# A change to a kernel

A Trainium2 kernel in raw Bass. Each change is traced through the code before it is run; then its result is given, and at the end why.

## The inputs

From the reference program:

~~~python
D_MODEL = 1024
BATCH = 1
SEQ = 512
DEPTH = 1
HEAD_DIM = 64
N_HEADS_A = 8
N_HEADS_B = 8
N_HEADS = N_HEADS_A + N_HEADS_B
D_A = N_HEADS_A * HEAD_DIM
D_B = N_HEADS_B * HEAD_DIM
D_MIX = D_A + D_B
N_IDX_HEADS = 4
IDX_DIM = 64
TOPK_MAX = 256
DIL_PATTERNS = ((128, 1), (512, 4), (2048, 16))
BLOCK = 128
N_BUCKETS = 32
MAX_DISTANCE = 128
EPS = 1e-6
SPLITS = (D_A, D_A, D_A, D_A, N_IDX_HEADS * IDX_DIM, IDX_DIM, N_IDX_HEADS, D_B, D_B, D_B, D_B)
D_IN = sum(SPLITS)
N_HEADS_2 = 8
N_KV = 2
GROUP = N_HEADS_2 // N_KV
ROT_DIM = HEAD_DIM // 4
ROPE_THETA = 500000.0
CMP_BLOCK = 32
CMP_STRIDE = 16
CMP_HIDDEN = 4 * HEAD_DIM
SEL_BLOCK = 64
SEL_TOPK = 16
WINDOW = 512
Q_BLOCK = 128
N_NSA_BRANCHES = 3
ATTN_WIDTH = N_HEADS_2 * HEAD_DIM
KV_WIDTH = N_KV * HEAD_DIM
POOL_WIDTH = 512
POOL_WINDOWS = (2, 4, 8, 16)
POOL_GROUP = POOL_WIDTH // len(POOL_WINDOWS)
D_FF = 4 * D_MODEL
IN_WIDTH = sum(IN_SIZES)
NEG_INF = -1e30
FORCE_SCORE = 1e4
_drawn_inputs = setup_inputs
def setup_inputs(seed=0):
    out = dict(first_inputs(seed))
    for name, value in second_inputs(seed + 1).items():
        if name != "x":
            out[name + "_2"] = value
    return out
def setup_inputs(seed=0):
    import zlib
    import numpy as np
    out = dict(_drawn_inputs(seed))
    spreads = {}
    factors = {'norm_gain': 5.57,
     'rel_bias': 6.114,
     'q_norm_a': 8.0,
     'k_norm_a': 8.0,
     'q_norm_b': 8.0,
     'k_norm_b': 8.0,
     'cmp_pe_k_2': 64.0,
     'cmp_pe_v_2': 64.0,
     'norm_mix_2': 8.0,
     'cmp_k_w1_2': 8.0,
     'cmp_k_w2_2': 8.0,
     'cmp_v_w1_2': 8.0,
     'cmp_v_w2_2': 8.0,
     'w_branch_attn_2': 8.0,
     'pool_scale_2': 25.301,
     'norm_mlp_2': 37.083}
    for name, (base, spread) in spreads.items():
        noise = np.random.default_rng([zlib.crc32(name.encode()), seed]).standard_normal(out[name].shape)
        drawn = base * np.exp(spread * noise) if base else spread * noise
        out[name] = __import__('jax').numpy.asarray(drawn.astype(out[name].dtype))
    for name, factor in factors.items():
        out[name] = (out[name] * factor).astype(out[name].dtype)
    return out
~~~

## The kernel

This version passes the check below. Parts that the changes do not touch are left out, as marked.

~~~python
from contextlib import ExitStack
import numpy as np
import concourse.bass as bass
from concourse import mybir
F32 = mybir.dt.float32
F32R = mybir.dt.float32r
ALU = mybir.AluOpType
ACT = mybir.ActivationFunctionType
AX = mybir.AxisListType
P = 128
S = 512
D = 1024
NT = S // P
KC = D // P
HD = 64
NH = 8
# ... lines 17 to 29 left out
Q2, KV2, KWVG, POOL, MERGE = 0, 512, 1024, 1304, 1816
GATES = 24
G2 = 2
# ... lines 33 to 35 left out
NC = (S - CMP_BLOCK) // CMP_STRIDE + 1
NCP = NC + 1
# ... lines 38 to 41 left out
V_G1, V_G2, V_G3, V_QB, V_KB, V_QA, V_KA, V_PS, V_PEK, V_PEV, V_EPS, V_EPSQ, V_END = np.cumsum(
# ... lines 43 to 46 left out
UNIT = 1024
RAW_UNITS, HI_UNITS = 5, 4
# ... lines 49 to 72 left out
    half = N_BUCKETS // 2
# ... lines 74 to 82 left out
    def cols(a, c, n, at=0, width=512):
# ... lines 84 to 94 left out
def weight_units(w):
    w1, w2 = w["w_in"], w["w_in_2"]
# ... lines 97 to 102 left out
    def nats(a, name, c, n=512):
        return [(name, u, *rows(a, c, n, u)) for u in range(4)]
# ... lines 105 to 112 stand in the diff
    return units, branch
def build(nc, w, out):
    groups = weight_groups(w)
    number = {name: n for n, (name, _) in enumerate(groups)}
    units, branch = weight_units(w)
    unit_of = {(name, k): u for u, (name, k, _, _) in enumerate(units)}
    U2 = unit_of[("kv2", 0)]
# ... lines 120 to 141 left out
    A2 = [(g, i) for g in ("kv2", "kwvg", "q2") for i in range(NT)]
    A2 += [("pool", g) for g in range(4)]
# ... lines 144 to 151 stand in the diff
    A3 = [("ff", c) for c in range(DFF // P)]
    AT = {tile: n for n, tile in enumerate(A1 + A2 + A3)}
    BRANCH = [(0, 1), (1, 1), (0, 0), (1, 0)] + [(e, n) for e in range(2, KC) for n in (1, 0)]
    branch_last = {e: max(BRANCH.index((e, 0)), BRANCH.index((e, 1))) for e in range(KC)}
# ... lines 156 to 164 stand in the diff
    T2 += [("q2", c) for c in range(2)]
    T2 += [("kcT", 0)] + [("ec", n) for n in range(2)]
    AT_STEP = {50: 0, 54: 1, 58: 2}
# ... lines 168 to 174 stand in the diff
        def sb(name, shape):
            return ctx.enter_context(nc.sbuf_tensor(name, shape, F32))
        def sem(name):
            return ctx.enter_context(nc.semaphore(name))
        bank = [ctx.enter_context(nc.psum_tensor(f"bank{b}", [P, 512], F32)) for b in range(8)]
# ... lines 180 to 188 left out
        ARENA = 28900
        arena_at = nc.sbuf_base
        arena = sb("arena", [P, ARENA])
        used = [0]
        def region(n, at=None):
# ... lines 194 to 223 left out
        used[0] = 0
        q2 = region(NT * 512)
# ... lines 226 to 233 left out
        uT_at = used[0]
        uT = region(4 * S).rearrange("p (g s) -> p g s", g=4)
        ptmp_at = used[0]
        ptmp = [region(S) for _ in range(2)]
        ga_at = used[0]
# ... lines 239 to 242 left out
        hidk_at = used[0]
# ... lines 244 to 246 left out
        kcT = region(G2 * NCP).rearrange("p (g c) -> p g c", g=G2)
        vdiag = region(G2 * 4 * HD).rearrange("p (g n) -> p g n", g=G2)
        pmT = uT
        attn = region(NT * 512).rearrange("p (i n) -> p i n", i=NT)
# ... lines 251 to 256 stand in the diff
        ecT = dup[:, 1, :, :, :, :].rearrange("p i g r d -> p (i g r d)")
        ec_of = [ec.rearrange("p (m r c) -> p m r c", r=2, c=NCP)[:, :, n, :] for n in range(2)]
# ... lines 259 to 262 left out
        xn3 = region(2 * D, 18528 + 2 * D).rearrange("p (i n) -> p i n", i=2)
        gfin = region(D, ARENA - D)
        places = {"hT": hT_at, "wring": wring_at, "arena": arena_at}
        def half(name, n, at):
            return nc.alloc_sbuf_tensor_at(name, [P, n], F32R, offset=places[at[0]] + 4 * at[1])
        h_tmp = {"h2": [qk1[:, 1, 3, m, :] for m in (0, 3)], "h3": ptmp}
        h_hi = half("h_hi", KC * S, ("hT", 0))
        h_lo = half("h_lo", KC * S, ("wring", (RAW_UNITS + HI_UNITS) * UNIT))
        h3_lo = half("h3_lo", KC * S, ("arena", 22624))
        a_hi = half("a_hi", 4 * S, ("hT", 0))
        a_lo = half("a_lo", 4 * S, ("hT", 4 * S))
        q2T_hi = half("q2T_hi", 4 * S, ("arena", q2T_at))[:, :].rearrange("p (c s) -> p c s", c=4)
        q2T_lo = half("q2T_lo", 4 * S, ("arena", 0))[:, :].rearrange("p (c s) -> p c s", c=4)
        kT2_hi = half("kT2_hi", 4 * S, ("arena", kT2_at))[:, :].rearrange("p (m s) -> p m s", m=4)
# ... lines 277 to 282 stand in the diff
        u_hi = [half(f"u_hi{n}", UNIT, ("wring", UNIT * (RAW_UNITS + n))) for n in range(HI_UNITS)]
# ... lines 284 to 345 left out
        small2_in = sem("small2_in")
        ckv_in = [sem(f"ckv_in{m}") for m in range(2)]
# ... lines 348 to 362 left out
        a_full = sem("a_full")
        a_free = sem("a_free")
        t_full = sem("t_full")
        t_free = sem("t_free")
        r_full = sem("r_full")
        r_free = sem("r_free")
# ... lines 369 to 385 left out
        side_full = sem("side_full")
        side_free = sem("side_free")
        qk2_hi_done = sem("qk2_hi_done")
        kc_hi_done = sem("kc_hi_done")
        kc_lo_done = sem("kc_lo_done")
# ... lines 391 to 393 left out
        pooled = sem("pooled")
# ... lines 395 to 412 left out
        w2o_lo_done = sem("w2o_lo_done")
# ... lines 414 to 422 stand in the diff
        w_lo_done = sem("w_lo_done")
        ff_hi_done = sem("ff_hi_done")
        ff_lo_done = sem("ff_lo_done")
        relu_done = sem("relu_done")
# ... lines 427 to 432 stand in the diff
        R_BRANCH, R_OUT2, R_FF = 2 * NT, 2 * NT + 2 * KC, 4 * NT + 2 * KC
# ... lines 434 to 454 left out
        def _(sp):
# ... lines 456 to 495 left out
            for n, (name, parts) in enumerate(groups):
# ... lines 497 to 503 left out
                if name == "wo1":
                    for u in range(U2, U2 + RAW_UNITS):
                        load_unit(u)
                    sp.wait_ge(pv_done, NS)
                    for i in range(NT):
                        sp.dma_start(x[:, i, :], w["x"][0, i * P:(i + 1) * P, :]).then_inc(x_in, 16)
                    sp.dma_start(strip0, w["consts"][:, C_STRIP:C_STRIP + S]).then_inc(strip0_in, 16)
                if name == "block2":
                    for u in range(U2 + RAW_UNITS, len(units)):
                        load_unit(u)
                        if u == U2 + 5:
                            sp.wait_ge(zeroed, 1)
# ... lines 516 to 528 stand in the diff
                    for e in range(3, KC):
                        load_branch(e)
                if name == "f1_3":
                    sp.wait_ge(xn_done, 2 * NT)
                    sp.dma_start(gfin, w["norm_final_2"].to_broadcast([P, D])).then_inc(gfin_in, 16)
            for i in range(NT):
                sp.wait_ge(y_done, i + 1)
                sp.dma_start(out[0, i * P:(i + 1) * P, :], x[:, i, :]).then_inc(out_done, 16)
            sp.wait_ge(out_done, 16 * NT)
        def unit_arrived(eng, u):
            eng.wait_ge(unit_in[u % RAW_UNITS], 16 * sum(len(units[m][3]) for m in range(u % RAW_UNITS, u + 1, RAW_UNITS)))
# ... lines 540 to 544 left out
        def _(pe):
            mm = nc.tensor.matmul
            def a_bank(tile):
                n = AT[tile]
                if n >= 2:
                    pe.wait_ge(a_free, n - 1)
                return bank[n % 2]
            def t_bank(tile):
                n = TT[tile]
                if n >= 2:
                    pe.wait_ge(t_free, n - 1)
                return bank[4 + n % 2]
            def three(b, weights, cols, act, rows, weights_first, start, stop):
                (w_high, w_low), (a_high, a_low) = weights, act
                for n, (wt, a) in enumerate(((w_high, a_high), (w_high, a_low), (w_low, a_high))):
                    lhs, rhs = wt[:, cols], a[:, rows]
                    if not weights_first:
                        lhs, rhs = rhs, lhs
                    last = mm(b, lhs, rhs, start=(start and n == 0), stop=(stop and n == 2))
                return last
            def unit(u):
                return u_hi[u % HI_UNITS], u_lo[u % RAW_UNITS]
            def nat_unit(name, k, width=512, tiles=range(NT), behind=None):
                u = unit_of[(name, k)]
                pe.wait_ge(u_lo_done, u + 1)
                for i in tiles:
                    if k == 0:
                        if name == "kb":
# ... lines 573 to 579 stand in the diff
                        last = three(bank[i][:, 0:width], unit(u), slice(c * width, (c + 1) * width), (h_hi, h_lo),
                                     slice((2 * k + c) * S + i * P, (2 * k + c) * S + (i + 1) * P), False,
                                     2 * k + c == 0, 2 * k + c == KC - 1)
                    if k == 3:
                        last.then_inc(a_full, 1)
                    elif i == tiles[-1] and NT - 1 in tiles:
                        last.then_inc(nat_used, 1)
                    if behind is not None:
                        behind(k, i)
            def t_unit(name, e, chunks=range(KC), width=P):
                u = unit_of[(name, e)]
                if chunks[0] == 0:
                    pe.wait_ge(u_lo_done, u + 1)
                    a_bank((name, e))
                for k in chunks:
                    if u == 0:
                        pe.wait_ge(h_lo_done, k + 1)
                    last = three(bank[AT[(name, e)] % 2][0:width, :], unit(u), slice(k * width, (k + 1) * width), (h_hi, h_lo),
                                 slice(k * S, (k + 1) * S), True, k == 0, k == KC - 1)
                if chunks[-1] == KC - 1:
                    last.then_inc(a_full, 1)
# ... lines 601 to 686 left out
            def mixed_transposes(o):
                pe.wait_ge(o_free, o + 1)
                b = t_bank(("mx", o))
                for i in range(NT):
                    last = nc.tensor.transpose(b[:, i * P:(i + 1) * P], qk1[:, o // 4, o % 4, OUTS, i * P:(i + 1) * P], ident)
                last.then_inc(t_full, 1)
            pe.wait_ge(t_free, TT[("qk", "qb", 3)] + 1)
            pe.wait_ge(rel_free, IDX_HEADS * (NT - 1))
            for t in range(0, NS + 4, 2):
                if t == HALF:
                    pe.wait_ge(t_free, TT[("qk", "qa", 3)] + 1)
                if t < NS:
                    if t >= 2:
                        pe.wait_ge(l_done, t)
# ... lines 701 to 721 stand in the diff
                            pe.wait_ge(r_free, r - 3)
                        for k in range(KC):
                            last = product(bank[r % 4][:, :], i, n, k)
                        last.then_inc(r_full, 1)
            h2 = lambda i: h_transposes("h2", xn2, NT, [i])
# ... lines 727 to 729 left out
            def product1(b, i, n, j):
# ... lines 731 to 733 left out
                    pe.wait_ge(mixed_lo_done, j + 1)
                return three(b, (wo_high_of(n, k)[:, 0, :], wo_low_of(n, k)[:, 0, :]), slice(0, 512),
# ... lines 736 to 748 stand in the diff
                nat_unit("q2", k)
            pe.wait_ge(a_free, AT[("kwvg", NT - 1)] + 1)
            for n in range(4):
                if n == 2:
                    pe.wait_ge(rope_done, 1)
                for g in range(G2):
                    b = t_bank(("kv", n, g)) if n < 3 else bank[6 + g]
                    for i in range(NT):
# ... lines 757 to 764 stand in the diff
                b = a_bank((("hidk", "hidv")[m], 0))
                for c in range(2):
                    for j in range(16):
                        last = mm(b[:, 64 * c:64 * c + G2 * NC], ckv[name][:, j, c * P:(c + 1) * P],
                                  blk[m][:, :, :, j].rearrange("p g c -> p (g c)"), start=(j == 0), stop=(j == 15))
                last.then_inc(a_full, 1)
# ... lines 771 to 792 left out
            last.then_inc(a_full, 1)
            for e in range(4, 8):
                if e == 7:
                    pe.wait_ge(kcn_done, 1)
                    b = t_bank(("kcT", 0))
                    for g in range(G2):
                        last = nc.tensor.transpose(b[:, g * NCP:g * NCP + NC], kcn[0:NC, g, :, :].rearrange("p r d -> p (r d)"),
# ... lines 800 to 805 stand in the diff
            for i in range(NT):
                for m in range(NH // 2):
                    at = (i * NH // 2 + m) * NCP
                    k = slice(m // 2 * NCP, (m // 2 + 1) * NCP)
                    for s, (q, kc) in enumerate(((q2T_hi, kcT_hi), (q2T_hi, kcT_lo), (q2T_lo, kcT_hi))):
                        for n in range(2):
                            last = mm(bank[6 + n][:, at:at + NCP], q[rows(n), m, i * P:(i + 1) * P], kc[rows(n), k],
# ... lines 813 to 821 stand in the diff
                pe.wait_ge(cp_done, 2)
                b = t_bank(("ec", n))
                for k in range(4):
                    last = nc.tensor.transpose(b[:, k * P:(k + 1) * P], ec[:, (4 * n + k) * P:(4 * n + k + 1) * P], ident)
                last.then_inc(t_full, 1)
            pe.wait_ge(a_free, AT[("vcmp", 0)] + 1)
            for i in range(NT):
                pe.wait_ge(t_free, TT[("ec", i // 2)] + 1)
# ... lines 830 to 845 left out
            def turn2(u):
# ... lines 847 to 850 left out
                last.then_inc(t_full, 1)
            def value2(u):
# ... lines 853 to 855 left out
                pe.wait_ge(t_free, TT[("pt", NS + u)] + 1)
                if u % NH == 0:
                    pe.wait_ge(o_free, NS // NH + o - 1)
                for j in range(i + 1):
                    last = mm(bank[6 + o % 2][:, h * HD:(h + 1) * HD], probsT2[u % 2][:, j * P:(j + 1) * P], v2[br][:, j, g],
                              start=(j == 0), stop=(j == i))
# ... lines 862 to 871 stand in the diff
                    pair2(t)
# ... lines 873 to 879 left out
                if t in AT_STEP:
# ... lines 881 to 891 stand in the diff
                    pe.wait_ge(r_free, R + at - 3)
                act = (a_hi, a_lo) if n == 0 else (pm_hi, pm_lo)
                for k in range(4):
                    last = three(bank[(R + at) % 4][:, :], (br_hi[e % 2], br_lo[e % 3]), slice((4 * n + k) * P, (4 * n + k + 1) * P),
# ... lines 896 to 906 left out
            h3 = lambda i: h_transposes("h3", xn3, 2 * NT, [i])
# ... lines 908 to 910 left out
            def ff_tile(c, first, end):
                for k in range(KC):
# ... lines 913 to 919 stand in the diff
                a_bank(("ff", c))
# ... lines 921 to 924 left out
            pe.wait_ge(h_lo_done, halves("h3", NT - 1, 1) + 1)
            for c in range(2):
                ff_tile(c, 3 * P, S).then_inc(a_full, 1)
            pe.wait_ge(r_free, R)
# ... lines 929 to 946 left out
        def _(act):
# ... lines 948 to 952 left out
            def take(tile):
                n = AT[tile]
                kind, i = tile[0], tile[1]
# ... lines 956 to 991 left out
                elif kind == "hidv":
                    for c in range(2):
                        for g in range(G2):
                            src = b[:, 64 * c + g * NC:64 * c + (g + 1) * NC].unsqueeze(1).to_broadcast([P, 4, NC])
                            last = run(hidv[:, c, g, :, 0:NC], src, ACT.Gelu_apprx_tanh)
                elif kind == "kcmp":
                    src = b[0:NC, 0:G2 * HD].rearrange("p (g d) -> p g d", g=G2).unsqueeze(2).to_broadcast([NC, G2, 2, HD])
# ... lines 999 to 1056 left out
            def squares(base, r0, i):
                act.wait_ge(ss_done, base + i)
                act.wait_ge(r_free, r0 + 2 * (i + 1))
                run(junk[:, :], x[:, i, :], ACT.Square, accum_out=ss[:, base + i:base + i + 1]).then_inc(ss_done, 1)
                root(base, i)
# ... lines 1062 to 1078 left out
            def dense(tile):
                kind, i = tile[0], tile[1]
# ... lines 1081 to 1140 left out
            for m in range(12, 14):
                wo_high(m)
# ... lines 1143 to 1151 stand in the diff
                    n = TT[("kv", 2, m)] if m < 2 else 0
                    act.wait_ge(*((t_full, n + 1) if m < 2 else (side_full, m - 1)))
                    run(kT2_hi[:, m, :], bank[4 + n % 2 if m < 2 else 4 + m][:, :], ACT.Copy).then_inc(qk2_hi_done, 1)
                else:
                    c = m - 4
                    n = TT[("q2", c)] if c < 2 else 0
                    act.wait_ge(*((t_full, n + 1) if c < 2 else (side_full, c + 1)))
# ... lines 1159 to 1167 stand in the diff
                if kind == "hidk":
                    act.wait_ge(zeroed, 1)
# ... lines 1170 to 1185 stand in the diff
                    attn_high(AT_STEP[t - 1])
                takes(fill2, t)
# ... lines 1188 to 1207 left out
            def unit_hi(m):
                if m % 4 == 0:
                    arrived(act, f"f{1 + m // NF}_{m % NF // 4}")
                if m == 2:
                    act.wait_ge(t_full, TT[("h3", NT - 1, 1)] + 1)
                if m >= NF + 3:
                    act.wait_ge(unit_used, m - NF - 2)
                elif m >= 3:
                    act.wait_ge(a_full, AT[("ff", m - 3)] + 1)
# ... lines 1217 to 1225 stand in the diff
            unit_hi(2)
            def ff_high(k):
                run(ff_hi[k % 3][:, :], ffT[:, k, :], ACT.Copy).then_inc(ff_hi_done, 1)
# ... lines 1229 to 1234 left out
            for k in range(NF):
                if k == 1:
                    act.wait_ge(a_full, A2_END + NF)
# ... lines 1238 to 1250 left out
        def _(dve):
# ... lines 1252 to 1257 left out
            def norm(base, i, xn):
                dve.wait_ge(sq_done, base + i + 1)
                step(v.reciprocal(rs[:, base + i:base + i + 1], rs[:, base + i:base + i + 1]))
                if i >= 2:
                    dve.wait_ge(t_full, TT[("h2" if base == NT else "h3", i - 2, 1)] + 1)
                v.tensor_scalar(xn[:, i % 2, :], x[:, i, :], rs[:, base + i:base + i + 1], None, ALU.mult).then_inc(xn_done, 1)
# ... lines 1264 to 1284 left out
            def low(u):
                dve.wait_ge(u_hi_done, u + 1)
                cols = unit_cols(u)
                v.tensor_tensor(u_lo[u % RAW_UNITS][:, 0:cols], raw_unit(u),
                                u_hi[u % HI_UNITS][:, 0:cols].bitcast(F32), ALU.subtract).then_inc(u_lo_done, 1)
# ... lines 1290 to 1293 left out
            def take_halves(name, i, factor, lo):
                tmps = [h_tmp[name][c].rearrange("p (k s) -> p k s", k=4) for c in range(2)]
                for c in range(2):
                    n = TT[(name, i, c)]
                    if i > 0:
                        dve.wait_ge(h_lo_done, halves(name, i, c) - 1)
                    dve.wait_ge(t_full, n + 1)
                    by = zT[:, 4 * c:4 * c + 4, i * P:(i + 1) * P] if factor is None else \
                        small[:, factor + 4 * c:factor + 4 * c + 4].unsqueeze(2).to_broadcast([P, 4, P])
                    v.tensor_tensor(tmps[c], bank[4 + n % 2][:, :].rearrange("p (k s) -> p k s", k=4), by, ALU.mult).then_inc(t_free, 1)
                for c in range(2):
                    m = halves(name, i, c)
# ... lines 1306 to 1313 stand in the diff
                    v.tensor_tensor(xs, xs, bank[r % 4][:, :], ALU.add).then_inc(r_free, 1)
# ... lines 1315 to 1319 left out
            for k in range(KC):
                dve.wait_ge(h_hi_done, k + 1)
                v.scalar_tensor_tensor(h_lo[:, k * S:(k + 1) * S], bank[k][:, :], small[:, V_G1 + k:V_G1 + k + 1],
                                       h_hi[:, k * S:(k + 1) * S].bitcast(F32), ALU.mult, ALU.subtract).then_inc(h_lo_done, 1)
# ... lines 1324 to 1444 left out
            for u in range(2):
# ... lines 1446 to 1458 stand in the diff
            def rope(view, heads, cos, sin, n=P, tiles=NT):
                x1, x2 = view[:, :, :, 0:ROT], view[:, :, :, ROT:2 * ROT]
                size = tiles * heads * ROT
# ... lines 1462 to 1470 left out
            dve.wait_ge(a_free, AT[("kwvg", NT - 1)] + 1)
            for m in (2, 3):
                last = rope(dup[:, m, :, :, :, :].rearrange("p i g r d -> p i (g r) d"), 4, angles(C_COS, 4), angles(C_SIN, 4))
                if m == 2:
# ... lines 1475 to 1481 stand in the diff
                for g in range(G2):
                    n = TT[("kv", m, g)]
                    dve.wait_ge(t_full, n + 1)
                    for half in range(2):
                        rows = slice(half * HD, (half + 1) * HD)
                        src = bank[4 + n % 2][rows, 16 * half:16 * half + NC * 16].rearrange("p (c j) -> p c j", j=16)
                        pos = small[rows, pe_at:pe_at + 16].unsqueeze(1).to_broadcast([HD, NC, 16])
                        last = v.tensor_tensor(blk[m][rows, g, :, :], src, pos, ALU.add)
# ... lines 1490 to 1502 stand in the diff
            for u in range(16, 20):
                low(U2 + u)
            dve.wait_ge(side_full, 4)
            for c in range(4):
                dve.wait_ge(qk2_hi_done, 4 + c + 1)
# ... lines 1508 to 1514 stand in the diff
            pcos = consts[0:NC, C_PCOS:C_PCOS + ROT].unsqueeze(1).unsqueeze(1).to_broadcast([NC, 1, 4, ROT])
# ... lines 1516 to 1520 left out
            dve.wait_ge(t_full, n + 1)
            dve.wait_ge(zeroed, 1)
            v.tensor_copy(kcT[:, :, 0:NC], bank[4 + n % 2][:, 0:G2 * NCP].rearrange("p (g c) -> p g c", g=G2)[:, :, 0:NC]).then_inc(t_free, 1)
            dve.wait_ge(kc_hi_done, 1)
            v.tensor_tensor(kcT_lo[:, :], kcT.rearrange("p g c -> p (g c)"), kcT_hi[:, :].bitcast(F32), ALU.subtract).then_inc(kc_lo_done, 1)
# ... lines 1526 to 1555 left out
            part = heads(junk[:, 0:512])
            def weigh2(o):
# ... lines 1558 to 1563 left out
                v.tensor_tensor(part, heads(bank[6 + o % 2][:, :]), gr.unsqueeze(2).to_broadcast([P, NH, HD]), ALU.mult).then_inc(o_free, 1)
            def collect2(o):
# ... lines 1566 to 1568 left out
                if o % 2 == 0:
                    step(ins)
# ... lines 1571 to 1581 stand in the diff
            for t in range(0, NS + 6, 2):
                for u in (t, t + 1):
                    if u < NS:
                        n = (steps2[u][0] + 1) * P
                        dve.wait_ge(s_full, NS + u + 1)
                        if u >= 4:
                            dve.wait_ge(t_full, TT[("pt", NS + u - 4)] + 1)
# ... lines 1589 to 1616 left out
            R = 2 * NT
            for at, (e, n) in enumerate(BRANCH):
# ... lines 1619 to 1632 left out
                v.tensor_tensor(m_lo[e][:, :], gaT[:, e, :], m_hi[e][:, :].bitcast(F32), ALU.subtract).then_inc(m_lo_done, 1)
            R += 2 * KC
            NF = DFF // P
            def unit_lo(m):
                dve.wait_ge(w_hi_done, m + 1)
                if m < NF:
                    src, cut = slot(f"f1_{m // 4}")[:, :, (m % 4) * P:(m % 4 + 1) * P], lambda t: t[:, :].rearrange("p (k n) -> p k n", k=KC)
                else:
# ... lines 1641 to 1650 stand in the diff
            R += 2 * NT
            for m in range(2, NF):
                unit_lo(m)
            for k in range(NF):
# ... lines 1655 to 1657 left out
                v.tensor_tensor(ff_lo[k % 3][:, :], ffT[:, k, :], ff_hi[k % 3][:, :].bitcast(F32), ALU.subtract).then_inc(ff_lo_done, 1)
# ... lines 1659 to 1672 left out
        def _(pool):
# ... lines 1674 to 1720 left out
            for n, width in enumerate(POOL_WINDOWS):
                pool.wait_ge(a_free, AT[("pool", n)] + 1)
                src, shift, k = uT[:, n, :], 1, 0
                while shift < width:
# ... lines 1725 to 1727 left out
                    src, shift, k = dst, 2 * shift, k + 1
                g.tensor_tensor(src[:, 0:16], src[:, 0:16], consts[:, C_INV + 16 * n:C_INV + 16 * n + 16], ALU.mult)
                link(g.tensor_scalar(src[:, 16:S], src[:, 16:S], 1.0 / width, None, ALU.mult))
                g.tensor_tensor(uT[:, n, :], src, uT[:, n, :], ALU.subtract).then_inc(pooled, 1)
                pool.wait_ge(pooled, n + 1)
_CONSTANTS = ("consts", "onehot", "vec_add")
_DIRECT = ("x", "rel_bias", "w_in", "w_out", "w_in_2", "cmp_k_w1_2", "cmp_k_w2_2", "cmp_v_w1_2", "cmp_v_w2_2",
           "w_branch_attn_2", "pool_w_2", "w_branch_pool_2", "w_out_2", "w_ff1_2", "w_ff2_2")
def kernel(**inputs):
    from concourse import bacc
    from concourse.bass_utils import run_bass_kernel_spmd
    a = {k: np.asarray(v) for k, v in inputs.items()}
    arrays = dict(zip(_CONSTANTS, shape_constants()))
# ... lines 1741 to 1746 stand in the diff
    blocks = lambda pe: pe[0].reshape(2, 16, HD).transpose(0, 2, 1).reshape(P, 16)
    arrays["small"] = np.ascontiguousarray(np.concatenate(
# ... lines 1749 to 1758 left out
~~~

## The check

Each version is built for the chip and then run in the instruction-level simulator with its race detector on. The run must end, and the outputs must be finite and agree with the reference within bounds. A version can fail by a data race, a semaphore race, a deadlock, NaN or inf, wrong values, a read of memory that it has not written, or a refusal by the build. The simulator fills memory that was never written with NaN and refuses most reads of bytes that still belong to an earlier tile.

## Change 1, to the kernel above

~~~diff
--- before.py
+++ after.py
@@ -105,8 +105,9 @@
     units = many(w1, "qi", QI, 2) + [("ki", 0, HD + IDX_HEADS, [cols(w1, KI, HD + IDX_HEADS)])]
     for name, c in zip(HEADED, (KB, QB, VB, KA, QA, VA)):
         units += nats(w1, name, c)
+    kwvg = [("kwvg", u, 280, [(0, 280, w["w_kwvg"][:, 560 * u:560 * (u + 1)].rearrange("p (k n) -> p k n", n=280))]) for u in range(4)]
     units += many(w1, "zb", ZB) + many(w1, "za", ZA)
-    units += nats(w2, "kv2", KV2) + nats(w2, "kwvg", KWVG, 280) + nats(w2, "q2", Q2)
+    units += nats(w2, "kv2", KV2) + kwvg + nats(w2, "q2", Q2)
     units += many(w2, "pool", POOL) + many(w2, "ga", MERGE, KC) + many(w2, "gb", MERGE + D, KC)
     branch = [[(4 * P * n, 4 * P, P, w[a][:, P * e:P * (e + 1)].rearrange("(k p) n -> p k n", p=P))
                for n, a in enumerate(("w_branch_attn_2", "w_branch_pool_2"))] for e in range(KC)]
@@ -144,8 +145,7 @@
     A2 += [("hidk", 0), ("hidv", 0)]
     A2 += [("ga", e) for e in range(4)]
     A2 += [("kcmp", 0), ("vcmp", 0)]
-    A2 += [("ga", e) for e in range(4, 8)]
-    A2 += [("pm", g) for g in range(4)]
+    A2 += [tile for g in range(4) for tile in (("ga", 4 + g), ("pm", g))]
     A2 += [("gb", e) for e in range(2)]
     A2_DENSE = len(A2)
     A2 += FILL2
@@ -156,9 +156,9 @@
     A1_END, A2_END = len(A1), len(A1) + len(A2)
     T1 = [("wi", 0)] + [("qk", g, i) for g in ("kb", "qb", "ka", "qa") for i in range(NT)]
     for t in range(0, NS + 4, 2):
+        if t % NH == 0 and t >= 16:
+            T1 += [("mx", (t - 16) // NH)]
         T1 += [("pt", t - 2 + n) for n in range(2) if 2 <= t < NS + 2]
-        if t % NH == 6 and t >= 14:
-            T1 += [("mx", (t - 14) // NH)]
     T1 += [("mx", NS // NH - 1)]
     T2 = [("h2", i, c) for i in range(NT) for c in range(2)]
     T2 += [("kv", n, g) for n in range(3) for g in range(G2)]
@@ -168,7 +168,6 @@
     T3 = []
     for t in range(0, NS + 4, 2):
         T3 += [("pt", NS + t - 2 + n) for n in range(2) if 2 <= t < NS + 2]
-        T3 += [("at", AT_STEP[t])] if t in AT_STEP else []
     T3 += [("at", NT - 1)] + [("h3", i, c) for i in range(NT) for c in range(2)]
     TT = {tile: n for n, tile in enumerate(T1 + T2 + T3)}
     with ExitStack() as ctx:
@@ -251,6 +250,7 @@
         ckv = {"ck": gbT.rearrange("p e s -> p (e s)").rearrange("p (k n) -> p k n", n=256),
                "cv": gaT.rearrange("p e s -> p (e s)").rearrange("p (k n) -> p k n", n=256)}
         ccw = region(2 * 2 * HD).rearrange("p (m k d) -> p m k d", m=2, k=2)
+        poolw_at = used[0]
         poolw = region(4 * P).rearrange("p (g d) -> p g d", g=4)
         assert used[0] <= ARENA, used
         ec = dup[:, 0, :, :, :, :].rearrange("p i g r d -> p (i g r d)")
@@ -277,6 +277,11 @@
         kT2_lo = half("kT2_lo", 4 * S, ("arena", 8 * S))[:, :].rearrange("p (m s) -> p m s", m=4)
         kcT_hi = half("kcT_hi", G2 * NCP, ("arena", hidk_at))
         kcT_lo = half("kcT_lo", G2 * NCP, ("arena", hidk_at + G2 * NCP))
+        gb_at = ga_at + KC * S
+        uT_hi = half("uT_hi", 4 * S, ("arena", gb_at + 2 * S))
+        uT_lo = half("uT_lo", 4 * S, ("arena", uT_at))
+        poolw_hi = half("poolw_hi", 4 * P, ("arena", gb_at + 6 * S))
+        poolw_lo = half("poolw_lo", 4 * P, ("arena", poolw_at))
         pm_hi = half("pm_hi", 4 * S, ("arena", blk_at))
         pm_lo = half("pm_lo", 4 * S, ("arena", uT_at))
         u_lo = [half(f"u_lo{n}", UNIT, ("wring", UNIT * n)) for n in range(RAW_UNITS)]
@@ -414,9 +419,13 @@
         m_hi_done = sem("m_hi_done")
         m_lo_done = sem("m_lo_done")
         pm_done = sem("pm_done")
+        pool_hi_done = sem("pool_hi_done")
+        pool_lo_done = sem("pool_lo_done")
         pm_lo_done = sem("pm_lo_done")
         at_hi_done = sem("at_hi_done")
         attn_done = sem("attn_done")
+        at_full = sem("at_full")
+        at_free = sem("at_free")
         h_lo_done = sem("h_lo_done")
         h_hi_done = sem("h_hi_done")
         w_hi_done = sem("w_hi_done")
@@ -427,6 +436,8 @@
         dve_step = sem("dve_step")
         y_done = sem("y_done")
         out_done = sem("out_done")
+        def at_bank(i):
+            return bank[i % 2 if i < NT - 1 else 4 + TT[("at", i)] % 2]
         def slot(name, width=512):
             s = number[name] % RING
             return wring[:, s * SLOT:(s + 1) * SLOT].rearrange("p (k n) -> p k n", n=width)
@@ -516,13 +527,12 @@
                             for m, a in enumerate(("cmp_k_w2_2", "cmp_v_w2_2")):
                                 sp.dma_start(ccw[:, m, :, :], w[a].rearrange("(k p) d -> p k d", p=P)).then_inc(small2_in, 16)
                             sp.dma_start(poolw, w["pool_w_2"].rearrange("g c d -> c g d")).then_inc(small2_in, 16)
-                        if U2 + 5 <= u < U2 + 16:
-                            at = u - U2 - 5
-                            for piece in range((3 * at + 1) // 2, min(16, (3 * at + 4) // 2)):
-                                m, half, j = piece // 8, piece // 4 % 2, 4 * (piece % 4)
-                                src = w[("cmp_k_w1_2", "cmp_v_w1_2")[m]][half * D:(half + 1) * D, :]
-                                sp.dma_start(ckv[("ck", "cv")[m]][half * HD:(half + 1) * HD, j:j + 4, :],
-                                             src.rearrange("(j d) n -> d j n", d=HD)[:, j:j + 4, :]).then_inc(ckv_in[m], 16)
+                        if U2 + 9 <= u < U2 + 17:
+                            for piece in range(2 * (u - U2 - 9), 2 * (u - U2 - 9) + 2):
+                                m, j = piece // 8, 2 * (piece % 8)
+                                src = w[("cmp_k_w1_2", "cmp_v_w1_2")[m]]
+                                sp.dma_start(ckv[("ck", "cv")[m]][:, j:j + 2, :], src[:, 256 * j:256 * (j + 2)].rearrange("p (j n) -> p j n", n=256))\
+                                    .then_inc(ckv_in[m], 16)
                     for e in range(3):
                         load_branch(e)
                 if name == "w2o1":
@@ -573,7 +583,7 @@
                             pe.wait_ge(a_free, AT[("qi", 1) if i > 0 else ("ki", 0)] + 1)
                         elif name == "kv2":
                             pe.wait_ge(h_lo_done, halves("h2", i, 1) + 1)
-                            pe.wait_ge(r_free, R_BRANCH)
+                            pe.wait_ge(r_free, R_BRANCH - NT + i + 1)
                         else:
                             pe.wait_ge(a_free, AT[(NATS[NATS.index(name) - 1], i)] + 1)
                     for c in range(2):
@@ -701,21 +711,21 @@
                     pair1(t)
                     fill(fill1, t)
                     fill(fill1, t + 1)
+                if t % NH == 0 and t >= 16:
+                    mixed_transposes((t - 16) // NH)
                 for n in range(2):
                     if 2 <= t < NS + 2:
                         turn1(t - 2 + n)
                     if 4 <= t:
                         value1(t - 4 + n)
-                if t % NH == 6 and t >= 14:
-                    mixed_transposes((t - 14) // NH)
             mixed_transposes(NS // NH - 1)
             pe.wait_ge(a_free, A1_END)
             pe.wait_ge(o_free, NS // NH)
             def residual(r0, ready, product, then):
                 for i in range(NT):
-                    if i >= 2:
-                        then(i - 2)
                     for n in range(2):
+                        if n == 1 and i >= 1:
+                            then(i - 1)
                         ready(i, n)
                         r = r0 + 2 * i + n
                         if r >= 4:
@@ -736,13 +746,13 @@
                              (qk1_half[:, at, c, MIX_HI, :], qk1_half[:, at, c, MIX_LO, :]), slice(i * P, (i + 1) * P),
                              False, j == 0, j == KC - 1)
             residual(0, ready1, product1, h2)
-            h2(2)
-            for k in range(4):
-                nat_unit("kv2", k, tiles=[0, 1])
-                if k == 1:
-                    h2(3)
-            for k in range(4):
-                nat_unit("kv2", k, tiles=[2, 3])
+            nat_unit("kv2", 0, tiles=[0, 1, 2])
+            h2(NT - 1)
+            nat_unit("kv2", 1, tiles=[0, 1, 2])
+            for k in range(2):
+                nat_unit("kv2", k, tiles=[NT - 1])
+            for k in range(2, 4):
+                nat_unit("kv2", k)
             for k in range(4):
                 nat_unit("kwvg", k, 280)
             for k in range(4):
@@ -757,8 +767,7 @@
                         last = nc.tensor.transpose(b[:, i * P:(i + 1) * P],
                                                    dup[:, n, i, g, :, :].rearrange("p r d -> p (r d)"), ident)
                     last.then_inc(t_full if n < 3 else side_full, 1)
-            for g in range(4):
-                t_unit("pool", g)
+                t_unit("pool", n)
             pe.wait_ge(t_free, TT[("kv", 1, G2 - 1)] + 1)
             for m, name in enumerate(("ck", "cv")):
                 pe.wait_ge(ckv_in[m], 16 * 8)
@@ -800,6 +809,9 @@
                                                    ident[0:NC, 0:NC])
                     last.then_inc(t_full, 1)
                 t_unit("ga", e)
+                pe.wait_ge(pool_lo_done, e - 2)
+                three(a_bank(("pm", e - 4))[:, :], (poolw_hi, poolw_lo), slice((e - 4) * P, (e - 3) * P), (uT_hi, uT_lo),
+                      slice((e - 4) * S, (e - 3) * S), True, True, True).then_inc(a_full, 1)
             pe.wait_ge(side_free, 4)
             pe.wait_ge(t_free, TT[("q2", 1)] + 1)
             pe.wait_ge(kc_lo_done, 1)
@@ -813,9 +825,6 @@
                                       start=(s == 0), stop=(s == 2))
                             if (i, m, s) == (NT - 1, NH // 2 - 1, 2):
                                 last.then_inc(cs_full, 1)
-            for g in range(4):
-                pe.wait_ge(pooled, g + 1)
-                mm(a_bank(("pm", g))[:, :], poolw[:, g, :], uT[:, g, :], start=True, stop=True).then_inc(a_full, 1)
             for e in range(2):
                 t_unit("gb", e)
             for n in range(2):
@@ -862,10 +871,14 @@
                 last.then_inc(pv_done, 1)
             def attn_transposes(i):
                 pe.wait_ge(attn_done, i + 1)
-                b = t_bank(("at", i))
+                if i == 0:
+                    pe.wait_ge(a_free, A2_END)
+                if i == 2:
+                    pe.wait_ge(at_free, 1)
+                b = at_bank(i) if i < NT - 1 else t_bank(("at", i))
                 for k in range(4):
                     last = nc.tensor.transpose(b[:, k * P:(k + 1) * P], attn[:, i, k * P:(k + 1) * P], ident)
-                last.then_inc(t_full, 1)
+                last.then_inc(at_full, 1)
             for t in range(0, NS + 4, 2):
                 if t < NS:
                     pe.wait_ge(l_done, NS + t)
@@ -881,11 +894,13 @@
                     attn_transposes(AT_STEP[t])
             pe.wait_ge(a_free, A2_END)
             pe.wait_ge(pm_lo_done, 4)
+            pe.wait_ge(at_free, NT - 1)
             R = 2 * NT
             for at, (e, n) in enumerate(BRANCH):
-                if at == 2:
+                if at == 1:
                     pe.wait_ge(o_free, 2 * NS // NH)
                     attn_transposes(NT - 1)
+                if at == 2:
                     pe.wait_ge(t_free, TT[("at", NT - 1)] + 1)
                 pe.wait_ge(br_lo_done, e + 1)
                 if at >= 4:
@@ -913,7 +928,6 @@
                     last = three(bank[AT[("ff", c)] % 2][:, first:end], (w_hi[ring3(c)], w_lo[ring3(c)]), slice(k * P, (k + 1) * P),
                                  (h_hi, h3_lo), slice(k * S + first, k * S + end), True, k == 0, k == KC - 1)
                 return last
-            h3(2)
             pe.wait_ge(r_free, R - 2)
             pe.wait_ge(h_lo_done, halves("h3", 2, 1) + 1)
             for c in range(2):
@@ -1143,9 +1157,9 @@
             for u in range(HI_UNITS):
                 high(U2 + u)
             for i in range(NT):
-                squares(NT, 0, i)
                 if i >= 1:
                     input_high("h2", i - 1)
+                squares(NT, 0, i)
             input_high("h2", NT - 1)
             def split_high(m):
                 if m < 4:
@@ -1159,9 +1173,9 @@
                     run(q2T_hi[:, c, :], bank[4 + n % 2 if c < 2 else 4 + c][:, :], ACT.Copy, scale=SCALE).then_inc(qk2_hi_done, 1)
             for tile in A2[:A2_DENSE]:
                 kind, i = tile
-                if tile == ("pool", 0):
-                    for m in range(4):
-                        split_high(m)
+                if tile in (("pool", 2), ("pool", 3)):
+                    for m in range(2):
+                        split_high(2 * (i - 2) + m)
                 if tile == ("ga", 0):
                     for m in range(4, 8):
                         split_high(m)
@@ -1170,16 +1184,22 @@
                 if tile == ("ga", 7):
                     act.wait_ge(t_free, TT[("kcT", 0)] + 1)
                     run(kcT_hi[:, :], kcT.rearrange("p g c -> p (g c)"), ACT.Copy).then_inc(kc_hi_done, 1)
-                if kind == "pm" and i == 0:
+                if tile == ("ga", 4):
+                    act.wait_ge(small2_in, 48)
+                    run(poolw_hi[:, :], poolw.rearrange("p g d -> p (g d)"), ACT.Copy).then_inc(pool_hi_done, 1)
+                    for g in range(4):
+                        act.wait_ge(pooled, g + 1)
+                        run(uT_hi[:, g * S:(g + 1) * S], uT[:, g, :], ACT.Copy).then_inc(pool_hi_done, 1)
+                if tile == ("gb", 0):
                     for n in range(2):
                         act.wait_ge(cl_done, n + 1)
                         run(ec_of[n], ec_of[n], ACT.Exp).then_inc(ce_done, 1)
                 dense(tile)
             def attn_high(i):
-                act.wait_ge(t_full, TT[("at", i)] + 1)
+                act.wait_ge(at_full, i + 1)
                 act.wait_ge(a_full, A2_END)
                 run(a_hi[:, :].rearrange("p (k s) -> p k s", k=4)[:, :, i * P:(i + 1) * P],
-                    bank[4 + TT[("at", i)] % 2][:, :].rearrange("p (k s) -> p k s", k=4), ACT.Copy).then_inc(at_hi_done, 1)
+                    at_bank(i)[:, :].rearrange("p (k s) -> p k s", k=4), ACT.Copy).then_inc(at_hi_done, 1)
             for t in range(NS):
                 exps(t, steps2, NS, den2, logits2)
                 if t - 1 in AT_STEP:
@@ -1217,9 +1237,9 @@
                 src, dst = unit_raw(m)
                 run(dst, src, ACT.Copy).then_inc(w_hi_done, 1)
             for i in range(NT):
-                squares(2 * NT, R_OUT2, i)
                 if i >= 1:
                     input_high("h3", i - 1)
+                squares(2 * NT, R_OUT2, i)
                 if i in (1, 2):
                     unit_hi(i - 1)
             input_high("h3", NT - 1)
@@ -1306,8 +1326,8 @@
                     dve.wait_ge(h_hi_done, m + 1)
                     part = lambda t: t[:, :].rearrange("p (k s) -> p k s", k=KC)[:, 4 * c:4 * c + 4, i * P:(i + 1) * P]
                     v.tensor_tensor(part(lo), tmps[c], part(h_hi).bitcast(F32), ALU.subtract).then_inc(h_lo_done, 1)
-            def add_x(r0, i):
-                for n in range(2):
+            def add_x(r0, i, halves_of=range(2)):
+                for n in halves_of:
                     r = r0 + 2 * i + n
                     dve.wait_ge(r_full, r + 1)
                     xs = x[:, i, n * 512:(n + 1) * 512]
@@ -1446,13 +1466,13 @@
                 low(U2 + u)
             dve.wait_ge(x_in, 16 * NT)
             for i in range(NT):
-                add_x(0, i)
+                add_x(0, i, [0])
+                if i >= 1:
+                    take_halves("h2", i - 1, V_G2, h_lo)
+                add_x(0, i, [1])
                 norm(NT, i, xn2)
                 if i < 2:
                     low(U2 + 2 + i)
-                if i >= 1 and i < NT - 1:
-                    take_halves("h2", i - 1, V_G2, h_lo)
-            take_halves("h2", NT - 2, V_G2, h_lo)
             take_halves("h2", NT - 1, V_G2, h_lo)
             for u in range(4, 11):
                 low(U2 + u)
@@ -1475,7 +1495,7 @@
                     step(last)
             last.then_inc(rope_done, 1)
             dve.wait_ge(rope_done, 1)
-            for u in range(11, 15):
+            for u in range(11, 13):
                 low(U2 + u)
             for m in range(2):
                 pe_at = (V_PEK, V_PEV)[m]
@@ -1490,13 +1510,14 @@
                         if half == 0:
                             step(last)
                     last.then_inc(t_free, 1)
-            dve.wait_ge(side_full, 2)
+                low(U2 + 13 + m)
             for m in range(4):
-                dve.wait_ge(qk2_hi_done, m + 1)
+                if m == 2:
+                    low(U2 + 15)
+                dve.wait_ge(qk2_hi_done, 2 * (m // 2) + 2)
                 src = bank[4 + TT[("kv", 2, m)] % 2] if m < 2 else bank[4 + m]
                 v.tensor_tensor(kT2_lo[:, m, :], src[:, :], kT2_hi[:, m, :].bitcast(F32), ALU.subtract)\
                     .then_inc(t_free if m < 2 else side_free, 1)
-            low(U2 + 15)
             dve.wait_ge(a_free, AT[("q2", NT - 1)] + 1)
             q2h = q2.rearrange("p (i h d) -> p i h d", i=NT, h=NH)
             rope(q2h, NH, angles(C_COS, NH), angles(C_SIN, NH)).then_inc(rope_done, 1)
@@ -1508,7 +1529,14 @@
                 src = bank[4 + TT[("q2", c)] % 2] if c < 2 else bank[4 + c]
                 v.scalar_tensor_tensor(q2T_lo[:, c, :], src[:, :], SCALE, q2T_hi[:, c, :].bitcast(F32), ALU.mult, ALU.subtract)\
                     .then_inc(t_free if c < 2 else side_free, 1)
-            for u in range(20, 24):
+            low(U2 + 20)
+            dve.wait_ge(pool_hi_done, 1)
+            v.tensor_tensor(poolw_lo[:, :], poolw.rearrange("p g d -> p (g d)"), poolw_hi[:, :].bitcast(F32), ALU.subtract).then_inc(pool_lo_done, 1)
+            for g in range(4):
+                dve.wait_ge(pool_hi_done, g + 2)
+                v.tensor_tensor(uT_lo[:, g * S:(g + 1) * S], uT[:, g, :], uT_hi[:, g * S:(g + 1) * S].bitcast(F32), ALU.subtract)\
+                    .then_inc(pool_lo_done, 1)
+            for u in range(21, 24):
                 low(U2 + u)
             dve.wait_ge(a_free, AT[("kcmp", 0)] + 1)
             dve.wait_ge(rope_done, 2)
@@ -1571,11 +1599,11 @@
                 else:
                     ins.then_inc(attn_done, 1)
             def attn_low(i):
-                n = TT[("at", i)]
                 dve.wait_ge(at_hi_done, i + 1)
                 part = lambda a: a[:, :].rearrange("p (k s) -> p k s", k=4)
-                v.tensor_tensor(part(a_lo)[:, :, i * P:(i + 1) * P], part(bank[4 + n % 2]),
-                                part(a_hi)[:, :, i * P:(i + 1) * P].bitcast(F32), ALU.subtract).then_inc(t_free, 1)
+                v.tensor_tensor(part(a_lo)[:, :, i * P:(i + 1) * P], part(at_bank(i)),
+                                part(a_hi)[:, :, i * P:(i + 1) * P].bitcast(F32), ALU.subtract)\
+                    .then_inc(at_free if i < NT - 1 else t_free, 1)
             dve.wait_ge(co_free, NT)
             dve.wait_ge(pooled, len(POOL_WINDOWS))
             dve.wait_ge(strip0_in, 16)
@@ -1641,10 +1669,11 @@
                     src, cut = slot(f"f2_{(m - NF) // 4}", D)[:, (m - NF) % 4, :], lambda t: t[:, :]
                 v.tensor_tensor(cut(w_lo[ring3(m)]), src, cut(w_hi[ring3(m)]).bitcast(F32), ALU.subtract).then_inc(w_lo_done, 1)
             for i in range(NT):
-                add_x(R, i)
-                norm(2 * NT, i, xn3)
+                add_x(R, i, [0])
                 if i >= 1:
                     take_halves("h3", i - 1, V_G3, h3_lo)
+                add_x(R, i, [1])
+                norm(2 * NT, i, xn3)
                 if i in (1, 2):
                     unit_lo(i - 1)
             take_halves("h3", NT - 1, V_G3, h3_lo)
@@ -1741,6 +1770,9 @@
     for name in _DIRECT:
         arr = a[name]
         arrays[name] = np.ascontiguousarray(arr if name in ("x", "rel_bias") else arr[0])
+    arrays["w_kwvg"] = np.ascontiguousarray(a["w_in_2"][0][:, KWVG:KWVG + 280].reshape(KC, P, 280).transpose(1, 0, 2).reshape(P, KC * 280))
+    for name in ("cmp_k_w1_2", "cmp_v_w1_2"):
+        arrays[name] = np.ascontiguousarray(a[name][0].reshape(2, 16, HD, 256).transpose(0, 2, 1, 3).reshape(P, 16 * 256))
     arrays["norm_final_2"] = np.ascontiguousarray(a["norm_final_2"].reshape(1, D))
     per_chunk = lambda g: g.reshape(-1, P).T
     per_head = lambda g: np.concatenate([g[0], g[0]])[:, None]
~~~

### Trace

1. The diff, in order:
   - `kwvg` is loaded from a packed `w_kwvg`.
   - A2 interleaves ("ga", 4+g) with ("pm", g).
   - T1 moves "mx" ahead of "pt".
   - T3 drops the "at" tiles found in AT_STEP and keeps ("at", NT-1).
   - `uT_hi`, `uT_lo`, `poolw_hi` and `poolw_lo` are new views of the arena.
   - New semaphores are `pool_hi_done`, `pool_lo_done`, `at_full` and `at_free`; `at_bank` is new.
   - The ckv DMAs are recut.
   - The kv2 `r_free` wait becomes per tile.
   - `mixed_transposes`, `residual`, the kv2 tile order and the pool units move.
   - "pm" becomes a split product.
   - `attn_transposes`, `attn_high` and `attn_low` use the new semaphores.
   - `add_x` is split into halves around `take_halves`.
   - The kT2 split and the `low` calls move.
   - The host packs arrays.

2. ckv. Do the counts still match `pe.wait_ge(ckv_in[m], 16 * 8)`? Units U2+9..U2+16 give pieces 0..15. Here m = piece//8 and j = 0, 2, ..., 14, so there are 8 DMAs per m and 128 arrives. The source slice is 512 columns, viewed as [128, 2, 256]. The host array is `reshape(2, 16, HD, 256).transpose(0, 2, 1, 3)`: row half*64+d, column 256*j+n. The old DMA placed the same element there. This closes.

3. kwvg. Unit u takes columns 560u..560u+559, which is chunks 2u and 2u+1 of 280 each. The host transposes (k, p, n) to (p, k, n), so this matches `slice(c * width, ...)`.

4. mx. With NS = 64 (AT_STEP reaches 58 inside `range(NS)`), the new condition holds at t = 16, 24, ..., 64, for o = 0..6. The PE calls `mixed_transposes` under the same condition, ahead of the turns, as T1 has it. Order and count agree.

5. Pool and kv interleave. Can DVE and PE block each other?
   - Pool 0 needs unit U2+12, which `range(11, 13)` provides.
   - Pool 1 needs U2+13, given after blk m=0, which needs only kv(0, g).
   - Pool 2 needs U2+14, after blk m=1.
   - Pool 3 needs U2+15, at m == 2 after `qk2_hi_done` reaches 2. ACT supplies those two before tile ("pool", 2), from kv(2, g), which the PE issued before pool 2.
   
   No cycle shows. The removed `side_full` wait is covered for m = 2, 3 by `qk2_hi_done` 4, since ACT itself waits for `side_full` 1 and 2. The placing of `high` is left out.

6. The split pm. Who writes each operand first?
   - `poolw_hi` is written by ACT after `small2_in` 48, and three DMAs of 16 give 48.
   - `uT_hi` is written after `pooled` g+1.
   - DVE writes `poolw_lo` and `uT_lo` over their own sources, element by element, after `pool_hi_done` 1 and g+2.
   - PE waits `pool_lo_done` e-2 = 2 for g = 0 and 5 for g = 3: one for poolw plus g+1.
   
   `uT_hi` and `poolw_hi` lie 2S..7S past `gb_at`. If that is the start of gbT, as the name says (its line is left out), they cover slices 2..6. The tiles ("gb", 0) and ("gb", 1) in the dense part write slices 0 and 1. The earlier tenant, "ck", was read by hidk, which ACT has already taken. This closes.

7. The at tiles in use of banks. i = 0, 1, 2 use banks 0, 1, 0. i = 0 waits `a_free` A2_END, i = 2 waits `at_free` 1, and the branch products wait `at_free` 3. `attn_low` gives `at_free` for i < 3. Reuse is guarded.

8. Now the semaphore that `attn_transposes` raises. The printed line is `last.then_inc(at_full, 1)`, for every i. `attn_high` waits `at_full` i+1, so it is met at 1, 2, 3 and 4. For i = 3, though, the tile is still numbered in TT: `T3 += [("at", NT - 1)] + [("h3", i, c) ...]`. Does anything raise `t_full` for that number?
   - The old line, `last.then_inc(t_full, 1)`, is replaced.
   - `attn_low` at i = 3 raises `t_free`, not `t_full`.
   - No other added line raises `t_full`.

9. Follow the count. Let N = TT[("at", 3)]. Before it, N tiles have raised `t_full`, so the value stays N after the transpose of at 3. Could the earlier total hold a spare? Old numbering and increments matched tile for tile in the printed lines (kv, pt, mx, ec, at), and a spare would have let every later `t_full` wait pass a tile early in the passing code. Nothing in the diff adds one.
   - `t_free` does reach N+1 through `attn_low`, so `t_bank` does not stop the PE at h3.
   - h3(0, 0) has number N+1 and raises `t_full` to N+1.
   - h3(0, 1) has number N+2 and raises it to N+2.

10. DVE in the last residual. At i = 1 it runs `add_x(R, 1, [0])`, then `take_halves("h3", 0, ...)`. For c = 0 it waits `dve.wait_ge(t_full, n + 1)` = N+2, met only once h3(0, 1) lands. For c = 1 it waits N+3, but `t_full` is N+2. The next raise is h3(1, 0), the transpose of `xn3` tile 1. That tile is written by `norm(2 * NT, 1, xn3)`, which stands after this `take_halves` on the same DVE queue. The body of `h_transposes` is left out, but it must follow `xn_done` to read `xn3`. DVE therefore waits for a tile it has yet to produce.

11. Does the verdict hang on that unseen wait? No. Even if every h3 transpose ran, the last, h3(3, 1), has number N+8 and its readers need N+9. With at 3 uncounted the eight h3 tiles bring `t_full` only to N+8. `take_halves("h3", 3, ...)` and `act.wait_ge(t_full, TT[("h3", NT - 1, 1)] + 1)` are never met, on any schedule.

12. The remaining places, briefly. `residual` calls `then(i - 1)` for 0..2 between the halves. The printed `h2(NT - 1)` supplies tile 3, and removing `h3(2)` matches since `then` now covers 2. kv2 covers tiles 0-2 and tile 3 for k = 0, 1, then all tiles for k = 2, 3. `nat_used` rises only where tile 3 is included, once per unit for k = 0, 1 and 2.

13. Weighing. The earlier stages show no race or unwritten read in the printed lines. The missing `t_full` increment for ("at", 3) is certain and schedule-independent. The forecast is a hang in the second block's last residual, with DVE waiting on `t_full`.

Verdict before the run: it deadlocks (chance of passing: 4 in 100).

### Result

The version failed with a data race.

~~~text
RaceCondition: Single-core race (core 0)
WRITE(pm_hi_64) without proper synchronization with prior op READ(kcT_hi_58) which is DVE instruction #548, but this WRITE is only synchronized with DVE instructions through #547.
Prior Instruction I-9147 : DVE TensorTensor wait:S[kc_hi_done]>=1 out=[dt.float32r@kcT_lo_59_set:[[64, 128], [1, 64]]] in=[dt.float32@arena_set+25504:[[28900, 128], [1, 64]], dt.float32@kcT_hi_58_set:[[64, 128], [1, 64]]] op=AluOpType.subtract  update:S[kc_lo_done]++1
Current Instruction I-7390 : ACT Activation wait:S[pm_done]>=4 out=[dt.float32r@pm_hi_64_set+1536:[[2048, 128], [1, 512]]] in=[dt.float32@arena_set+12896:[[28900, 128], [1, 512]], 0, 1, 0] func=ActivationFunctionType.Copy  update:S[a_free]++1
~~~

## Trying a fix

The ACT copy for ("pm", 3) writes `pm_hi` from word 1536 while DVE's `kcT_lo` subtraction may still read the 64 words of `kcT_hi`: `blk_at` likely lies 1984 words before `hidk_at`, so slice 3 ends over `kcT_hi`. Previously the "pm" products followed `pe.wait_ge(kc_lo_done, 1)` and the score products. Interleaved, product 3 precedes both, and `kcT_hi` can also be lost before PE reads it. The copy must follow both readers. Issuing only product 3 after the scores restores that through `a_full`, keeps A2's order and avoids unseen placements. Steps 8 to 11 hold too: ("at", 3) is numbered in T3 but raises only `at_full`. It must raise `t_full`, and `attn_high` must wait for that.

~~~diff
--- before.py
+++ after.py
@@ -801,4 +801,8 @@
                               start=(m == 0), stop=(m == 1))
             last.then_inc(a_full, 1)
+            def pm_product(g):
+                pe.wait_ge(pool_lo_done, g + 2)
+                three(a_bank(("pm", g))[:, :], (poolw_hi, poolw_lo), slice(g * P, (g + 1) * P), (uT_hi, uT_lo),
+                      slice(g * S, (g + 1) * S), True, True, True).then_inc(a_full, 1)
             for e in range(4, 8):
                 if e == 7:
@@ -810,7 +814,6 @@
                     last.then_inc(t_full, 1)
                 t_unit("ga", e)
-                pe.wait_ge(pool_lo_done, e - 2)
-                three(a_bank(("pm", e - 4))[:, :], (poolw_hi, poolw_lo), slice((e - 4) * P, (e - 3) * P), (uT_hi, uT_lo),
-                      slice((e - 4) * S, (e - 3) * S), True, True, True).then_inc(a_full, 1)
+                if e < 7:
+                    pm_product(e - 4)
             pe.wait_ge(side_free, 4)
             pe.wait_ge(t_free, TT[("q2", 1)] + 1)
@@ -826,4 +829,5 @@
                             if (i, m, s) == (NT - 1, NH // 2 - 1, 2):
                                 last.then_inc(cs_full, 1)
+            pm_product(3)
             for e in range(2):
                 t_unit("gb", e)
@@ -879,5 +883,5 @@
                 for k in range(4):
                     last = nc.tensor.transpose(b[:, k * P:(k + 1) * P], attn[:, i, k * P:(k + 1) * P], ident)
-                last.then_inc(at_full, 1)
+                last.then_inc(at_full if i < NT - 1 else t_full, 1)
             for t in range(0, NS + 4, 2):
                 if t < NS:
@@ -1197,5 +1201,5 @@
                 dense(tile)
             def attn_high(i):
-                act.wait_ge(at_full, i + 1)
+                act.wait_ge(*((at_full, i + 1) if i < NT - 1 else (t_full, TT[("at", i)] + 1)))
                 act.wait_ge(a_full, A2_END)
                 run(a_hi[:, :].rearrange("p (k s) -> p k s", k=4)[:, :, i * P:(i + 1) * P],
~~~

PE now waits for `kc_lo_done` and finishes the score products before product 3 raises `a_full`, so ACT's copy follows both readers. Products still match A2, and the scores use banks 6 and 7, so no count shifts. ("at", 3) now raises the count that its number needs, which closes the later hang. The main risk is a hidden fault further on, in the early `a_free` A2_END wait or the last residual, whose neighbouring lines are partly left out. Chance of passing: 66 in 100.

The patched version passed the check.

The pass confirms the two mends together; no run tested either alone, and the patched version was not run on a chip. The first cures the race by restoring order that both readers of `kcT_hi` need. It gives up product 3's place ahead of the score products. The try guessed, as it says, at where `blk_at` lies. Moving `kcT_hi` past the end of `pm_hi` is another place, if the words there are free.

## Why change 1 failed

The rule is that a buffer may be overwritten only after its last reader, on whichever queue that reader runs. Before the change the protection was indirect: PE waited for `kc_lo_done` and issued the score products, then the `pm` products, and ACT waited for those. The shared bytes were the same then. `pm_hi` takes 4*S = 2048 words. `blk`, whose allocation is left out, takes 2*G2*NC*16 = 1984 by its printed uses, so an overhang of 64 falls on `kcT_hi` if `hidk_at` follows `blk` directly. The message confirms that slice 3 of `pm_hi` shares bytes with `kcT_hi`.

The second fault has its own rule: a tile numbered in TT must raise the semaphore that its number counts, or the last waits are never met.

A chip would run the same risk from the race: the Trainium skill's architecture overview calls unsynced concurrent access to the same memory a real hazard.

The trace in hindsight. Step 6 went wrong. It checked the operands of the split `pm` product but never its result, `pm_hi = half("pm_hi", 4 * S, ("arena", blk_at))`, and closed. Step 13 then said that no race showed. Step 1 noted that A2 interleaves ("pm", g), yet no step asked what wait the `pm` tiles lost by going ahead of `pe.wait_ge(kc_lo_done, 1)`. The printed shapes and the moved loop were enough to raise the suspicion.

Steps 8 to 11 name a second fault that the printed code supports. Its hang was not seen in a run, because the race was reported first. The patched version raises and awaits `t_full` for ("at", NT - 1), so its pass does not show the hang by itself.

To carry over. When tiles move earlier in a queue, list the waits and reads they used to follow, and compare the byte ranges of their results, overhang past the old tenant included, with every buffer those reads still need.
